# A change to a kernel

A Trainium2 kernel in Tile. Each change is traced through the code before it is run; then its result is given, and at the end why.

## The inputs

From the reference program:

~~~python
D_MODEL = 1024
BATCH = 1
SEQ = 256
DEPTH = 1
GRID_W = 64
CTX_LEN = 256
N_MIXERS = 2
MIXER_DELTA = 0
MIXER_HYENA = 1
N_DELTA_LAYERS = (DEPTH - MIXER_DELTA + N_MIXERS - 1) // N_MIXERS
N_HYENA_LAYERS = (DEPTH - MIXER_HYENA + N_MIXERS - 1) // N_MIXERS
EPS = 1e-6
DN_HEAD_DIM = 128
DN_HEADS = D_MODEL // DN_HEAD_DIM
DN_INNER = DN_HEADS * DN_HEAD_DIM
DN_CONV = 5
DN_CHUNK = 64
DN_CHUNK_LOG2 = 6
DN_PROJ = 4 * DN_INNER + 4 * DN_HEADS
HY_WIDTH = D_MODEL
HY_SHORT = 3
HY_BANDS = 16
HY_EMB = 1 + 2 * HY_BANDS
HY_FF = 64
HY_FAST = 0.3
HY_SLOW = 1.5
HY_TARGET = 1e-2
PEER_HEADS = 8
PEER_NKEYS = 128
PEER_EXPERTS = PEER_NKEYS * PEER_NKEYS
PEER_DK = 256
PEER_TOPK = 16
PEER_BLOCK = 128
DEPTH_2 = 2
D_MIX = D_MODEL
SSD_WIDTH = D_MIX // 2
SSD_HEAD_DIM = 64
SSD_HEADS = SSD_WIDTH // SSD_HEAD_DIM
SSD_GROUPS = 2
SSD_STATE = 64
SSD_CONV = 4
SSD_CONV_DIM = SSD_WIDTH + 2 * SSD_GROUPS * SSD_STATE
SSD_CHUNK = 128
DT_MIN = 0.001
DT_MAX = 0.1
HGRN_WIDTH = D_MIX // 4
def setup_inputs(seed=0):
    out = dict(first_inputs(seed))
    for name, value in second_inputs(seed + 1).items():
        if name != "x":
            out[name + "_2"] = value
    return out
def setup_inputs(seed=0):
    import zlib
    import numpy as np
    out = dict(_drawn_inputs(seed))
    spreads = {}
    factors = {'norm_g': 3.61,
     'dn_norm_g': 5.266,
     'norm_mix_g_2': 3.36,
     'norm_ffn_g_2': 3.298,
     'final_norm_g_2': 2.896,
     'conv_b_2': 6.155,
     'ssd_d_2': 2.807,
     'ssd_norm_g_2': 5.566,
     'hgrn_lower_bounds_2': 6.656,
     'hgrn_norm_g_2': 8.0,
     'b_grp_2': 6.705,
     'b_exp_2': 5.292}
    for name, (base, spread) in spreads.items():
        noise = np.random.default_rng([zlib.crc32(name.encode()), seed]).standard_normal(out[name].shape)
        drawn = base * np.exp(spread * noise) if base else spread * noise
        out[name] = jnp.asarray(drawn.astype(out[name].dtype))
    for name, factor in factors.items():
        out[name] = (out[name] * factor).astype(out[name].dtype)
    return out
~~~

## The kernel

This version passes the check below. Parts that the changes do not touch are left out, as marked.

~~~python
from contextlib import ExitStack
import numpy as np
import concourse.bass as bass
import concourse.tile as tile
from concourse import mybir
F32 = mybir.dt.float32
F32R = mybir.dt.float32r
BF16 = mybir.dt.bfloat16
U32 = mybir.dt.uint32
AF = mybir.ActivationFunctionType
ALU = mybir.AluOpType
PSUM = bass.MemoryType.PSUM
EPS = 1e-6
D = 1024
KC = 8
NH = 8
# ... lines 17 to 21 left out
class Ker:
    def __init__(self, tc, a, out):
        self.tc, self.nc, self.a, self.out = tc, tc.nc, a, out
    def split_w(self, raw, pool, bufs, tag, eng="gpsimd"):
        nc = self.nc
        hi = pool.tile(list(raw.shape), F32R, name=tag + "h", bufs=bufs)
        lo = pool.tile(list(raw.shape), F32R, name=tag + "l", bufs=bufs)
        nc.scalar.activation(hi[:], raw, AF.Copy)
        e = nc.gpsimd if eng == "gpsimd" else nc.vector
        e.tensor_tensor(lo[:], raw, hi[:].bitcast(F32), ALU.subtract)
        return hi, lo
    def mm3(self, out, L, R, first, last):
        mm = self.nc.tensor.matmul
        mm(out, L[0], R[0], start=first, stop=False)
        mm(out, L[0], R[1], start=False, stop=False)
        mm(out, L[1], R[0], start=False, stop=last)
    def consts(self, st):
# ... lines 39 to 60 left out
        self.dram = st.enter_context(tc.tile_pool(name="scr", bufs=1, space=bass.MemoryType.DRAM))
        self.x = cp.tile([128, 2, D], F32, name="x")
    def sm(self, name):
        o, n = self.so[name]
        return self.small[:, o:o + n]
# ... lines 66 to 68 left out
        ps = pp.tile([128, 512], F32, name="adaps")
# ... lines 70 to 96 left out
    def gate_bcast(self, key, chunk, dst):
        t, g = divmod(2 * chunk, 4)
        d = self.ada_rows[key, t][:]
        self.nc.sync.dma_start(dst, bass.AP(tensor=d.tensor, offset=d.offset + g * 512, ap=[[0, 128], [1, 1024]]))
# ... lines 101 to 106 left out
    def norm_T(self, xt, ntile, st_pool, pt, g_cols, sh_cols, dst):
        nc = self.nc
        ss = st_pool.tile([128, ntile], F32, name="nss")
# ... lines 110 to 112 left out
        rs = self.rstd(st_pool, ss[:], ntile, 1.0 / D, EPS, "nrs")
# ... lines 114 to 121 left out
    def delta(self):
        tc, nc, a = self.tc, self.nc, self.a
        st = ExitStack()
        sp = st.enter_context(tc.tile_pool(name="d_s", bufs=1))
# ... lines 126 to 129 left out
        s1 = ExitStack()
        with s1:
            cx = s1.enter_context(tc.tile_pool(name="d_cx", bufs=1))
            pa = s1.enter_context(tc.tile_pool(name="d0_pa", bufs=1, space=PSUM))
            pp = s1.enter_context(tc.tile_pool(name="d0_pp", bufs=2, space=PSUM))
            pt = s1.enter_context(tc.tile_pool(name="d0_pt", bufs=2, space=PSUM))
            self.delta_in(cx, sp, ap_, pa, pp, pt)
        wp = st.enter_context(tc.tile_pool(name="d_w", bufs=2))
        wk = st.enter_context(tc.tile_pool(name="d_k", bufs=1))
        bp = st.enter_context(tc.tile_pool(name="d_b", bufs=1))
        pa = st.enter_context(tc.tile_pool(name="d_pa", bufs=1, space=PSUM))
        pt = st.enter_context(tc.tile_pool(name="d_pt", bufs=2, space=PSUM))
        pd = st.enter_context(tc.tile_pool(name="d_pd", bufs=5, space=PSUM))
        self.wp, self.wk, self.bp, self.pt, self.pd = wp, wk, bp, pt, pd
# ... lines 144 to 175 left out
    def delta_in(self, cx, sp, ap_, pa, pp, pt):
# ... lines 177 to 183 left out
        for s, src in ((0, xt), (1, ct)):
            gc = cx.tile([128, KC], F32, name=f"gcol{s}")
            nc.vector.scalar_tensor_tensor(gc[:], self.col("a", s, 1), 1.0, self.sm("norm_g0"), ALU.add, ALU.mult)
            def dst(k, ps, g, sh, s=s):
                sl = slice(s * 256, s * 256 + 256)
# ... lines 189 to 192 left out
        self.H = (self.hhi, self.hlo)
# ... lines 194 to 196 left out
        ps = pp.tile([128, 512], F32, name="pp")
# ... lines 198 to 230 left out
    def proj(self, ci, ntok):
        nc = self.nc
        raw = self.wp.tile([128, KC, 128], F32, name="dw")
        nc.sync.dma_start(raw[:], self.a["dn_w"][ci])
        W = self.split_w(raw[:], self.wp, 2, "dws")
        ps = self.pd.tile([128, 512], F32, name="pd")
# ... lines 237 to 239 left out
    def conv_silu2(self, ps, ci, ntok):
        nc, wk = self.nc, self.wk
# ... lines 242 to 250 left out
        acc = wk.tile([128, 528], F32, name="cacc", bufs=2)
# ... lines 252 to 268 left out
    def l2(self, tp, nb, extra, dst):
        nc, wk = self.nc, self.wk
        ss = wk.tile([128, 4], F32, name="l2ss", bufs=2)
        junk = wk.tile([128, 128], F32, name="junk")
        for b in range(nb):
            nc.scalar.activation(junk[:], tp[:, b, :], AF.Square, accum_out=ss[:, b:b + 1])
        rs = self.rstd(wk, ss[:, 0:nb], nb, extra, 4 * EPS * extra, "l2rs")
# ... lines 276 to 282 left out
    def gmul(self, out, in0, in1):
        self.nc.gpsimd.tensor_tensor(out, in0, in1, ALU.mult)
    def head_k(self, h, A, a0):
        nc, wk, bp, pd = self.nc, self.wk, self.bp, self.pd
# ... lines 287 to 323 left out
    def head_vq(self, h):
        nc, wk, bp, pd = self.nc, self.wk, self.bp, self.pd
# ... lines 326 to 333 left out
        qT = wk.tile([128, 2, 128], F32, name="qT")
# ... lines 335 to 346 left out
        nc, wk, pd = self.nc, self.wk, self.pd
# ... lines 348 to 391 left out
    def delta_out(self):
        nc, a, wk, wp, bp, pd, pt = self.nc, self.a, self.wk, self.wp, self.bp, self.pd, self.pt
        gs = bp.tile([128, 3, D], F32, name="gs", tag="A")
        for j in range(8):
            raw = wp.tile([128, KC, 128], F32, name="dw")
            nc.sync.dma_start(raw[:], a["dn_w"][24 + j])
            W = self.split_w(raw[:], wp, 2, "dws")
# ... lines 399 to 401 left out
            gT = wk.tile([128, 256], F32, name="gT", tag="w512", bufs=6)
# ... lines 403 to 408 left out
            self.gmul(gj, gj, self.sm("dn_norm_g").unsqueeze(1).to_broadcast([128, 2, 128]))
        yy = bp.tile([128, 2, KC, 256], F32R, name="yy", tag="Y")
        yh, yl = yy[:, 0], yy[:, 1]
        ss = wk.tile([128, 16], F32, name="oss")
        junk = wk.tile([128, 128], F32, name="junk")
        for h in range(NH):
            for b in range(2):
                nc.scalar.activation(junk[:], self.o[:, h, b, :], AF.Square, accum_out=ss[:, h * 2 + b:h * 2 + b + 1])
            rs = self.rstd(wk, ss[:, h * 2:h * 2 + 2], 2, 4.0 / 128, 4 * EPS, "ors")
            y = wk.tile([128, 2, 128], F32, name="yg", tag="w512", bufs=6)
            for b in range(2):
                nc.vector.scalar_tensor_tensor(y[:, b, :], self.o[:, h, b, :], rs[:, b:b + 1],
# ... lines 421 to 425 left out
            nc.scalar.activation(yh[:, h, :], f, AF.Copy)
            nc.vector.tensor_tensor(yl[:, h, :], f, yh[:, h, :].bitcast(F32), ALU.subtract)
        gt = gs[:, 2, :]
        self.gate_bcast("a", 2, gt)
        nc.sync.dma_start(self.x[:], a["x"].rearrange("b (i p) d -> p (b i) d", p=128))
        acc = [pd.tile([128, 512], F32, name="pd") for _ in range(4)]
        for k in range(KC):
            raw = wp.tile([128, D], F32, name="dw")
            nc.sync.dma_start(raw[:], a["dn_w_out"][0, k * 128:(k + 1) * 128, :])
            raw = raw[:].rearrange("p (k c) -> p k c", k=KC)
            W = [w[:].rearrange("p k c -> p (k c)") for w in self.split_w(raw, wp, 2, "dws")]
            for i in range(2):
                for j in range(2):
                    self.mm3(acc[i * 2 + j][:], [y[:, k, i * 128:(i + 1) * 128] for y in (yh, yl)],
                             [w[:, j * 512:(j + 1) * 512] for w in W], k == 0, k == KC - 1)
        self.nw = 6
        self.residual(acc, gt, wk)
        tap(nc, "h1", self.x[:])
    def residual(self, acc, gt, wk):
        nc = self.nc
        for i in range(2):
            for j in range(2):
                sl = slice(j * 512, (j + 1) * 512)
                t = wk.tile([128, 512], F32, name="rest", tag="w512", bufs=self.nw)
                nc.vector.tensor_mul(t[:], acc[i * 2 + j][:], gt[:, sl])
                nc.vector.tensor_add(self.x[:, i, sl], self.x[:, i, sl], t[:])
    def softplus(self, pool, out, x, shape):
        nc = self.nc
        e = pool.tile(shape, F32, name="sp_e")
        s = pool.tile(shape, F32, name="sp_s")
        p = pool.tile(shape, F32, name="sp_p")
# ... lines 457 to 469 left out
    def blk_inverse(self, A, Y):
        nc, bp, wk, pd, pt = self.nc, self.bp, self.wk, self.pd, self.pt
        L = bp.tile([128, 32, 32], F32, name="Lt")
# ... lines 473 to 481 left out
        for j in range(31):
# ... lines 483 to 486 left out
            nc.vector.tensor_tensor(po, L[:, j, j + 1:32].unsqueeze(2).to_broadcast([128, n, m]),
                                    T[:, j, 0:m].unsqueeze(1).to_broadcast([128, n, m]), ALU.mult)
# ... lines 489 to 493 left out
        for q in range(8):
# ... lines 495 to 497 left out
            for v in range(2):
# ... lines 499 to 501 left out
                nc.scalar.activation(P5[lo], ps[lo, :, 0:32], AF.Copy)
            for v in range(2):
# ... lines 504 to 506 left out
                nc.scalar.activation(Y[lo, P0:P0 + 4, hi], ps[lo, :, 32:64], AF.Copy, scale=-1.0)
# ... lines 508 to 511 left out
            nc.scalar.activation(X6[:], tp[0:64, :, 0:64], AF.Copy)
# ... lines 513 to 516 left out
            nc.scalar.activation(P6[:], ps[0:64, :, 0:64], AF.Copy)
            for p in range(4):
                mm(ps[0:64, p, 64:128], X6[:, p, :], P6[:, p, :], start=True, stop=True)
            nc.scalar.activation(Y[0:64, P0:P0 + 4, 64:128], ps[0:64, :, 64:128], AF.Copy, scale=-1.0)
            if q % 2 == 1:
                tp = pt.tile([128, 4, 128], F32, name="tp")
                for p in range(4):
                    nc.tensor.transpose(tp[:, p, :], Y[:, P0 + p, :], self.ident)
                nc.scalar.activation(Y[:, P0:P0 + 4, :], tp[:], AF.Copy)
    def peer(self):
        tc, nc, a = self.tc, self.nc, self.a
        st = ExitStack()
# ... lines 529 to 534 stand in the diff
            gc = wk.tile([128, KC], F32, name="pgc", bufs=1)
            nc.vector.scalar_tensor_tensor(gc[:], self.col("a", 0, 4), 1.0, self.sm("norm_g1"), ALU.add, ALU.mult)
            def dst(k, ps, g, sh):
                t = wk.tile([128, 256], F32, name="pnt", bufs=2)
                nc.vector.tensor_scalar(t[:], ps, g, sh, ALU.mult, ALU.add)
# ... lines 540 to 580 stand in the diff
                fx = wk.tile([128, 2, 16], F32, name="tf")
                for p in range(2):
                    self.top16(sc[:, i, p, :], v[:, p, :], ix[:, p, :], wk, 128)
                nc.gpsimd.tensor_copy(fx[:], ix[:])
                cand = wk.tile([128, 16, 16], F32, name="cand", bufs=1)
                nc.vector.tensor_tensor(cand[:], v[:, 0, :].unsqueeze(2).to_broadcast([128, 16, 16]),
                                        v[:, 1, :].unsqueeze(1).to_broadcast([128, 16, 16]), ALU.add)
                pos = wk.tile([128, 16], U32, name="pos")
                self.top16(cand[:].rearrange("p a b -> p (a b)"), top[:, i, h, :], pos[:], wk, 256)
                ab = wk.tile([128, 2, 16], U32, name="ab")
                abf = wk.tile([128, 2, 16], F32, name="abf")
                nc.vector.tensor_scalar(ab[:, 0, :], pos[:], 4, None, ALU.logical_shift_right)
                nc.vector.tensor_scalar(ab[:, 1, :], pos[:], 15, None, ALU.bitwise_and)
                nc.vector.tensor_copy(abf[:], ab[:])
                for p in range(2):
                    oh = wk.tile([128, 16, 16], F32, name="oh", bufs=1)
                    nc.vector.tensor_tensor(oh[:], iota16.unsqueeze(1).to_broadcast([128, 16, 16]),
# ... lines 598 to 607 stand in the diff
            nc.vector.tensor_reduce(z[:], e[:], mybir.AxisListType.X, ALU.add)
            nc.vector.reciprocal(z[:], z[:])
            nc.vector.tensor_tensor(e[:], e[:], z[:].unsqueeze(2).to_broadcast([128, NH, 16]), ALU.mult)
            tp = pt.tile([128, 4, 128], F32, name="tp")
# ... lines 612 to 630 stand in the diff
        nc.vector.max(v[:, 0:8], src)
        nc.vector.max_index(ix[:, 0:8], v[:, 0:8], src)
# ... lines 633 to 693 stand in the diff
        self.cm = st.enter_context(tc.tile_pool(name="l_c", bufs=1))
        self.mw = st.enter_context(tc.tile_pool(name="l_mw", bufs=2))
        c2 = self.cm.tile([128, a["const2"].shape[1]], F32, name="const2")
        nc.sync.dma_start(c2[:], a["const2"])
        self.lmask = [c2[:, i * 128:(i + 1) * 128].bitcast(U32) for i in range(8)]
        self.DM = [c2[:, 1024 + i * 512:1024 + (i + 1) * 512].rearrange("p (h t) -> p h t", h=4) for i in range(2)]
        self.cosT = c2[:, 2048:2112].rearrange("p (i f) -> p i f", i=2)
        self.sinT = c2[:, 2112:2176].rearrange("p (i f) -> p i f", i=2)
        lb = self.sm("hgrn_lb").rearrange("p (l c) -> p l c", l=2)
        t = self.cm.tile([128, 8, 2], F32, name="lbt")
        V = nc.vector
        V.tensor_max(t[:, 0], lb[:, 0], lb[:, 1])
        for l in range(2):
            V.tensor_sub(t[:, 1 + l], lb[:, l], t[:, 0])
        nc.scalar.activation(t[:, 1:3], t[:, 1:3], AF.Exp)
        V.tensor_add(t[:, 3], t[:, 1], t[:, 2])
        V.reciprocal(t[:, 3], t[:, 3])
        for l in range(2):
            V.tensor_mul(t[:, 1 + l], t[:, 1 + l], t[:, 3])
        V.tensor_sub(t[:, 4], t[:, 1], t[:, 1])
        V.tensor_add(t[:, 5], t[:, 1], t[:, 2])
        V.tensor_sub(t[:, 5], t[:, 5], t[:, 1])
        self.fc = self.cm.tile([128, 2, 2, 2], F32, name="fc")
        for l in range(2):
            V.tensor_scalar(self.fc[:, l, 0], t[:, 4 + l], -0.5, 0.5, ALU.mult, ALU.add)
            V.tensor_scalar(self.fc[:, l, 1], t[:, 4 + l], 0.5, 0.5, ALU.mult, ALU.add)
        for l in range(2):
            self.mixer(l)
            self.moe(l)
        with ExitStack() as s1:
            wp = s1.enter_context(tc.tile_pool(name="f_w", bufs=1))
# ... lines 725 to 731 stand in the diff
        tc, nc, a = self.tc, self.nc, self.a
        st = ExitStack()
        sp = st.enter_context(tc.tile_pool(name="m_s", bufs=1))
        wp = st.enter_context(tc.tile_pool(name="m_w", bufs=2))
        wk = st.enter_context(tc.tile_pool(name="m_k", bufs=2))
        pt = st.enter_context(tc.tile_pool(name="m_pt", bufs=2, space=PSUM))
        pd = st.enter_context(tc.tile_pool(name="m_pd", bufs=6, space=PSUM))
        s2 = sp.tile([128, SM2_W], F32, name="small2")
        nc.sync.dma_start(s2[:], a["small2"][l])
# ... lines 741 to 743 left out
        hh = sp.tile([128, KC, 256], F32R, name="mh")
        hl = sp.tile([128, KC, 256], F32R, name="ml")
        self.mod_norm(key, S2("norm_mix"), 0, hh, hl, wk, pt)
        H = (hh, hl)
        pdt = lambda: pd.tile([128, 512], F32, name="pd")
        def chan(ci):
            raw = wp.tile([128, KC, 128], F32, name="mw")
            nc.sync.dma_start(raw[:], a["w2_c"][l, ci])
            W = self.split_w(raw[:], wp, 2, "mws")
            ps = pdt()
            for k in range(KC):
                self.mm3(ps[:, 0:256], [w[:, k, :] for w in W], [h[:, k, :] for h in H], k == 0, k == KC - 1)
            return ps
        def tokm(gi):
            ps = [pdt() for _ in range(2)]
            for kc in range(4):
                raw = wp.tile([128, 2, 512], F32, name="mw")
                nc.sync.dma_start(raw[:], a["w2_t"][l, gi, kc])
                W = [w[:].rearrange("p k c -> p (k c)").rearrange("p (k c) -> p k c", k=2) for w in
                     self.split_w(raw[:].rearrange("p k c -> p (k c)").rearrange("p (k c) -> p k c", k=KC), wp, 2, "mws")]
                for k in range(2):
                    for i in range(2):
                        self.mm3(ps[i][:], [h[:, kc * 2 + k, i * 128:(i + 1) * 128] for h in H],
                                 [w[:, k, :] for w in W], kc + k == 0, kc * 2 + k == KC - 1)
            return ps
        ymix = sp.tile([128, 2, D], F32, name="ymix")
        with ExitStack() as s3:
            hp = s3.enter_context(tc.tile_pool(name="m_h", bufs=1))
            hg = self.hgrn_scores(l, chan, sp, hp, wk, pd)
        lp = st.enter_context(tc.tile_pool(name="m_l", bufs=1))
        dps = chan(0)
        dtT = wk.tile([8, 256], F32, name="dtT")
        nc.scalar.activation(dtT[:], dps[0:8, 0:256], AF.Copy)
# ... lines 777 to 782 left out
        for i in range(2):
            nc.scalar.activation(vi[:, i, :], g1[i][:, 0:256], AF.Copy)
# ... lines 785 to 790 left out
        for i in range(2):
            nc.scalar.activation(rv[:, i, :], g3[i][:, 0:256], AF.Copy)
# ... lines 793 to 800 left out
        yh, yl = hh, hl
        for k in range(KC):
# ... lines 803 to 806 left out
            nc.scalar.activation(yh[:, k, :], f, AF.Copy)
            nc.vector.tensor_tensor(yl[:, k, :], f, yh[:, k, :].bitcast(F32), ALU.subtract)
        gt = lp.tile([128, D], F32, name="gmix")
        self.gate_bcast(key, 2, gt[:])
        acc = [pdt() for _ in range(4)]
        for k in range(KC):
            raw = wp.tile([128, D], F32, name="mw")
            nc.sync.dma_start(raw[:], a["w_out_2"][l, k * 128:(k + 1) * 128, :])
            W = [w[:].rearrange("p k c -> p (k c)") for w in
                 self.split_w(raw[:].rearrange("p (k c) -> p k c", k=KC), wp, 2, "mws")]
            for i in range(2):
                for j in range(2):
                    self.mm3(acc[i * 2 + j][:], [y[:, k, i * 128:(i + 1) * 128] for y in (yh, yl)],
                             [w[:, j * 512:(j + 1) * 512] for w in W], k == 0, k == KC - 1)
        self.nw = 8
        self.residual(acc, gt, wk)
        tap(nc, f"xm{l}", self.x[:])
        st.close()
    def mod_norm(self, key, gcol, c0, hh, hl, wk, pt):
# ... lines 826 to 828 left out
        def dst(k, ps, g, sh):
            t = wk.tile([128, 256], F32, name="mnt", tag="w256", bufs=4)
            nc.vector.tensor_scalar(t[:], ps, g, sh, ALU.mult, ALU.add)
            nc.scalar.activation(hh[:, k, :], t[:], AF.Copy)
            nc.vector.tensor_sub(hl[:, k, :], t[:], hh[:, k, :].bitcast(F32))
        with ExitStack() as s2:
            n1 = s2.enter_context(self.tc.tile_pool(name="m_n", bufs=1))
            self.norm_T(self.x, 2, n1, pt, gc, self.col(key, 0, c0), dst)
    def silu2(self, dst, src, wk):
        nc = self.nc
        n = src.shape[-1]
        t = wk.tile([128, 512], F32, name="sil", tag="w512", bufs=8)
        nc.scalar.activation(t[:, 0:n], src, AF.Tanh, scale=0.5)
        nc.vector.scalar_tensor_tensor(dst, t[:, 0:n], 1.0, src, ALU.add, ALU.mult)
    def conv4(self, ps, j, sp, wk, S2):
# ... lines 844 to 846 left out
        nc.scalar.activation(z[:, 3:259], ps[:, 0:256], AF.Copy)
        w = S2("conv_w")[:, j * 4:j * 4 + 4]
        acc = wk.tile([128, 256], F32, name="c4a", tag="w256", bufs=4)
        nc.vector.tensor_scalar(acc[:], z[:, 0:256], w[:, 0:1], S2("conv_b")[:, j:j + 1], ALU.mult, ALU.add)
        for t in range(1, 4):
            nc.vector.scalar_tensor_tensor(acc[:], z[:, t:t + 256], w[:, t:t + 1], acc[:], ALU.mult, ALU.add)
        s = sp.tile([128, 256], F32, name=f"xbc{j}")
        self.silu2(s[:], acc[:], wk)
        return s
    def hgrn_scores(self, l, chan, sp, hp, wk, pd):
# ... lines 857 to 878 left out
        acc = sp.tile([128, 2, 2, 2, 128], F32, name="hsc")
# ... lines 880 to 928 left out
    def hgrn_ret_out(self, l, hg, vi, sg, qkT, rv, rg, ymix, sp, wk, pd, S2):
        nc = self.nc
        acc, off = hg
        rs = sp.tile([128, 3, 2, 2, 128], F32, name="rsc")
# ... lines 933 to 941 left out
        for i in range(2):
# ... lines 943 to 953 left out
            ss = wk.tile([128, 8], F32, name="oss")
# ... lines 955 to 963 left out
    def ssd(self, l, dtT, xbc, sz, ymix, sp, wk, pt, pd, S2):
# ... lines 965 to 977 left out
        ps = pd.tile([128, 512], F32, name="pd")
# ... lines 979 to 996 left out
        ps = [pd.tile([128, 3, 128], F32, name="pd") for _ in range(2)]
# ... lines 998 to 1005 left out
        for i in range(2):
# ... lines 1007 to 1032 left out
            ss = wk.tile([128, 2], F32, name="sss")
            junk = wk.tile([128, 256], F32, name="sjunk", tag="w256", bufs=4)
            for g in range(2):
                nc.scalar.activation(junk[:], yf[:, g * 256:g * 256 + 256], AF.Square, accum_out=ss[:, g:g + 1])
            rs = self.rstd(wk, ss[:], 2, 1.0 / 256, 4 * EPS, "srs")
            for g in range(2):
                gs = slice(g * 256, g * 256 + 256)
                nc.vector.scalar_tensor_tensor(ymix[:, i, gs], yf[:, gs], rs[:, g:g + 1], S2("ssd_g")[:, gs],
                                               ALU.mult, ALU.mult)
    def moe(self, l):
        tc, nc, a = self.tc, self.nc, self.a
        st = ExitStack()
        sp = st.enter_context(tc.tile_pool(name="x_s", bufs=1))
        wk = st.enter_context(tc.tile_pool(name="x_k", bufs=2))
# ... lines 1047 to 1050 left out
        gt = sp.tile([128, D], F32, name="gffn")
        self.gate_bcast(key, 5, gt[:])
        wr = sp.tile([128, KC, 36], F32, name="wr")
        nc.sync.dma_start(wr[:], a["w2_r"][l])
        xh = sp.tile([128, 2, D], F32R, name="xh")
        xl = sp.tile([128, 2, D], F32R, name="xl")
# ... lines 1057 to 1060 left out
        W = sp.tile([128, 2, 32], F32, name="Wc")
        R = sp.tile([128, 2, 32], F32, name="Rk")
        cnt = sp.tile([128, 32], F32, name="cnt")
        s1 = ExitStack()
        with s1:
            pt = s1.enter_context(tc.tile_pool(name="x_pt", bufs=2, space=PSUM))
            pr = s1.enter_context(tc.tile_pool(name="x_pr", bufs=2, space=PSUM))
            n1 = s1.enter_context(tc.tile_pool(name="x_n", bufs=1))
            lps = pr.tile([36, 256], F32, name="lps")
            def dst(k, ps, g, s):
# ... lines 1071 to 1073 left out
            xn = self.norm_T(self.x, 2, n1, pt, gc, sh, dst)
            nc.scalar.activation(xh[:], xn[:], AF.Copy)
            nc.vector.tensor_sub(xl[:], xn[:], xh[:].bitcast(F32))
            lt = n1.tile([36, 256], F32, name="lt")
            nc.scalar.activation(lt[:], lps[:], AF.Copy)
# ... lines 1079 to 1082 left out
            nc.vector.tensor_add(lg[:], tp[:, 0:2, 0:36], S2("b_r").unsqueeze(1).to_broadcast([128, 2, 36]))
            tap(nc, f"lg{l}", lg[:])
            for i in range(2):
                self.route(lg[:, i, :], E[:, i, :], W[:, i, :], n1)
# ... lines 1087 to 1096 left out
        tap(nc, f"W{l}", W[:])
# ... lines 1098 to 1104 left out
        self.moe_round(l, xh, xl, R, W, gc, sh, gt, sp, wk)
        if EXTRA_ROUNDS:
            n = nc.values_load(nr[0:1, 0:1], min_val=0, max_val=3)
            with tc.For_i(0, n, 1):
                nc.vector.tensor_scalar(R[:], R[:], -64.0, None, ALU.add)
                self.moe_round(l, xh, xl, R, W, gc, sh, gt, sp, wk)
        tap(nc, f"xo{l}", self.x[:])
        st.close()
    def route(self, lg, E, W, n1):
        nc = self.nc
        V = nc.vector
        t = lambda n, w, dt=F32: n1.tile([128, w], dt, name=n)
        iota = self.sm("iota")
        g8 = t("g8", 8)
        V.memset(g8[:], -3.0e38)
        V.tensor_copy(g8[:, 0:4], lg[:, 0:4])
        m8, i8, gi = t("m8", 8), t("i8", 8, U32), t("gi", 8)
        V.max(m8[:], g8[:])
        V.max_index(i8[:], m8[:], g8[:])
        V.tensor_copy(gi[:], i8[:])
        e4, z = t("e4", 4), t("z4", 2)
        V.tensor_scalar(e4[:], lg[:, 0:4], m8[:, 0:1], None, ALU.subtract)
        nc.scalar.activation(e4[:], e4[:], AF.Exp, accum_out=z[:, 0:1])
        V.reciprocal(z[:, 0:1], z[:, 0:1])
        oh = t("oh4", 4)
        V.tensor_scalar(oh[:], iota[:, 0:4], gi[:, 0:1], None, ALU.is_equal)
        sel = n1.tile([128, 8, 4], F32, name="selg")
        V.tensor_tensor(sel[:], lg[:, 4:36].rearrange("p (g e) -> p e g", g=4), oh[:].unsqueeze(1).to_broadcast([128, 8, 4]),
                        ALU.mult)
        ing = t("ing", 8)
        V.tensor_reduce(ing[:], sel[:], mybir.AxisListType.X, ALU.add)
        V.max(m8[:], ing[:])
        V.max_index(i8[:], m8[:], ing[:])
        ei = t("ei", 8)
        V.tensor_copy(ei[:], i8[:])
        V.scalar_tensor_tensor(ei[:, 0:2], gi[:, 0:1].to_broadcast([128, 2]), 8.0, ei[:, 0:2], ALU.mult, ALU.add)
        w = t("w2", 4)
        V.tensor_scalar(w[:, 0:2], m8[:, 0:2], m8[:, 0:1], None, ALU.subtract)
        nc.scalar.activation(w[:, 0:2], w[:, 0:2], AF.Exp, accum_out=w[:, 2:3])
        V.reciprocal(w[:, 2:3], w[:, 2:3])
        V.tensor_mul(w[:, 2:3], w[:, 2:3], z[:, 0:1])
        V.tensor_scalar(w[:, 0:2], w[:, 0:2], w[:, 2:3], None, ALU.mult)
        a, b = t("ea", 32), t("eb", 32)
        V.tensor_scalar(a[:], iota[:, 0:32], ei[:, 0:1], None, ALU.is_equal)
        V.tensor_scalar(b[:], iota[:, 0:32], ei[:, 1:2], None, ALU.is_equal)
        V.tensor_add(E, a[:], b[:])
        V.tensor_scalar(a[:], a[:], w[:, 0:1], None, ALU.mult)
        V.scalar_tensor_tensor(W, b[:], w[:, 1:2], a[:], ALU.mult, ALU.add)
    def moe_round(self, l, xh, xl, R, W, gc, sh, gt, sp0, wk):
        tc, nc, a = self.tc, self.nc, self.a
        st = ExitStack()
        sp = st.enter_context(tc.tile_pool(name="r_s", bufs=1))
        pw = st.enter_context(tc.tile_pool(name="r_pw", bufs=4, space=PSUM))
        pa = st.enter_context(tc.tile_pool(name="r_pa", bufs=1, space=PSUM))
        acc = [pa.tile([128, 512], F32, name=f"macc{n}") for n in range(4)]
# ... lines 1160 to 1169 stand in the diff
            load(4 * q)
            load(4 * q + 1)
            sel = wk.tile([128, 2, 4, 64], F32R, name="sel")
            sw = wk.tile([128, 2, 4, 64], F32, name="selw")
            for i in range(2):
                nc.vector.tensor_tensor(sel[:, i], iota, R[:, i, 4 * q:4 * q + 4].unsqueeze(2).to_broadcast([128, 4, 64]),
                                        ALU.is_equal)
                self.gmul(sw[:, i], sel[:, i].bitcast(F32),
                          W[:, i, 4 * q:4 * q + 4].unsqueeze(2).to_broadcast([128, 4, 64]))
            xe = wk.tile([128, KC, 256], F32, name="xe")
            for k in range(KC):
                ps = pw.tile([128, 512], F32, name="pw")
                ks = slice(k * 128, (k + 1) * 128)
                for i in range(2):
                    r = sel[:, i].rearrange("p e s -> p (e s)")
# ... lines 1185 to 1187 left out
            for pr in range(2):
# ... lines 1189 to 1210 left out
                nc.scalar.activation(hT[:], tp[:, 0:2, :], AF.Copy)
                ds = wk.tile([128, D], F32, name="ds")
                for n in range(2):
# ... lines 1214 to 1220 left out
                    else:
                        nc.scalar.activation(ds[:, 0:512], ps[:], AF.Copy)
                for i in range(2):
                    for n in range(2):
                        mm(acc[2 * i + n][:], sT[:, i * 128:(i + 1) * 128], ds[:, n * 512:(n + 1) * 512],
                           start=e0 == 0, stop=e0 == 30)
        self.nw = 2
        self.residual(acc, gt, wk)
        st.close()
SMALL = [("norm_g0", 8), ("dn_conv", 120), ("a_log", 16), ("dt_bias", 16), ("dn_norm_g", 128), ("norm_g1", 8), ("iota", 128), ("hgrn_lb", 4)]
# ... lines 1231 to 1240 left out
def layout(inp):
# ... lines 1242 to 1250 left out
    sm = {
# ... lines 1252 to 1254 left out
        "norm_g1": colv(f["norm_g"][0, 1]), "iota": bc(i.astype(np.float32)),
        "hgrn_lb": f["hgrn_lower_bounds_2"].reshape(2, 2, 128).transpose(2, 0, 1).reshape(128, 4),
    }
    o["small"] = c(np.concatenate([sm[n] for n, _ in SMALL], 1))
    for n in ("x", "ctx", "ada_w", "ada_b", "w_ada_2", "b_ada_2", "dn_w_out", "peer_v", "final_g", "w_out_2", "final_norm_g_2"):
        o[n] = f[n]
    o["peer_wq"] = c(f["peer_w_q"][0].reshape(8, 128, 16, 128).transpose(2, 1, 0, 3))
    o["peer_keys"] = c(f["peer_keys"][0].reshape(16, 128, 128).transpose(2, 0, 1))
    o["peer_u"] = c(f["peer_u"][0].reshape(128, 128, 8, 128).transpose(0, 3, 2, 1))
# ... lines 1264 to 1267 left out
    for l in range(2):
# ... lines 1269 to 1275 left out
        s2.append(np.concatenate([d[n] for n, _ in SM2], 1))
# ... lines 1277 to 1291 left out
    st = [1280] + [1544, 1672, 1288, 1416] + [512 + 128 * t for t in range(6)]
# ... lines 1293 to 1296 left out
    gu = np.concatenate([f["w_gate_2"], f["w_up_2"]], -1)
# ... lines 1298 to 1321 left out
~~~

## The check

Each version is built for the chip and then run in the instruction-level simulator with its race detector on. The run must end, and the outputs must be finite and agree with the reference within bounds. A version can fail by a data race, a semaphore race, a deadlock, NaN or inf, wrong values, a read of memory that it has not written, or a refusal by the build. The simulator fills memory that was never written with NaN and refuses most reads of bytes that still belong to an earlier tile. Tile gives a tile its slot at its first write; tiles of one tag take their slots in the order in which the code first writes them, while other ready work may be reordered; a deadlock over slots is found when the kernel is built.

## Change 1, to the kernel above

~~~diff
--- before.py
+++ after.py
@@ -529,6 +529,10 @@
         sp = st.enter_context(tc.tile_pool(name="p_s", bufs=1))
         hh = sp.tile([128, KC, 256], F32R, name="ph")
         hl = sp.tile([128, KC, 256], F32R, name="pl")
+        H = (hh, hl)
+        self.ewp = wp = st.enter_context(tc.tile_pool(name="e_w", bufs=3))
+        self.nraw, self.nspl = 0, 0
+        self.xd = self.dram.tile([128, 2, D], F32, name="xd")
         with ExitStack() as s1:
             wk = s1.enter_context(tc.tile_pool(name="p_n", bufs=1))
             pt = s1.enter_context(tc.tile_pool(name="p_npt", bufs=2, space=PSUM))
@@ -540,41 +544,69 @@
                 nc.scalar.activation(hh[:, k, :], t[:], AF.Copy)
                 nc.vector.tensor_sub(hl[:, k, :], t[:], hh[:, k, :].bitcast(F32))
             self.norm_T(self.x, 2, wk, pt, gc, self.col("a", 0, 3), dst)
+            nc.sync.dma_start(self.xd[:], self.x[:])
         gp = st.enter_context(tc.tile_pool(name="p_G", bufs=1))
         G = gp.tile([128, 128, 256], F32, name="G")
-        with ExitStack() as s1:
-            wk = s1.enter_context(tc.tile_pool(name="p_k", bufs=2))
-            pt = s1.enter_context(tc.tile_pool(name="p_pt", bufs=2, space=PSUM))
-            self.peer_route(s1, wk, pt, (hh, hl), G)
-        with ExitStack() as s1:
-            self.peer_experts(s1, (hh, hl), G)
+        ek = st.enter_context(tc.tile_pool(name="e_k", bufs=1))
+        self.eph = st.enter_context(tc.tile_pool(name="e_ph", bufs=3, space=PSUM))
+        self.eG_, self.eH, self.ek = G, H, ek
+        n = self.peer_route(G)
+        self.peer_experts(st, G, n)
         st.close()
-    def peer_route(self, st, wk, pt, H, G):
+    def rawt(self):
+        n = self.nraw % 3
+        self.nraw += 1
+        if n < 2:
+            return self.x[:, n, :]
+        return self.ewp.tile([128, D], F32, name="raw", bufs=1)[:]
+    def esplit(self, src, eng):
+        raw = self.rawt()
+        self.nc.sync.dma_start(raw if len(src.shape) == 2 else raw.rearrange("p (k c) -> p k c", k=KC), src)
+        return [w[:] for w in self.split_w(raw, self.ewp, 3, "es", eng)]
+    def hidden(self, W):
+        ps = self.eph.tile([128, 256], F32, name="hps")
+        W = [w.rearrange("p (k c) -> p k c", k=KC) for w in W]
+        for k in range(KC):
+            self.mm3(ps[:], [w[:, k, :] for w in W], [x[:, k, :] for x in self.eH], k == 0, k == KC - 1)
+        return ps
+    def utile(self, i, tb, eng):
+        nc, G = self.nc, self.eG_
+        ps = self.hidden(self.esplit(self.a["peer_u"][i], eng))
+        if tb < 256:
+            nc.scalar.activation(G[:, i, tb:256], ps[:, tb:256], AF.Gelu)
+        if tb:
+            h = self.ek.tile([128, 256], F32, name="eh", bufs=1)
+            nc.scalar.activation(h[:, 0:tb], ps[:, 0:tb], AF.Gelu)
+            nc.vector.tensor_mul(G[:, i, 0:tb], h[:, 0:tb], G[:, i, 0:tb])
+    def peer_route(self, G):
         tc, nc, a = self.tc, self.nc, self.a
+        st = ExitStack()
         kp = st.enter_context(tc.tile_pool(name="p_r", bufs=1))
-        ps_p = st.enter_context(tc.tile_pool(name="p_ps", bufs=2, space=PSUM))
-        ps_s = st.enter_context(tc.tile_pool(name="p_ss", bufs=2, space=PSUM))
-        ps_g = st.enter_context(tc.tile_pool(name="p_sg", bufs=2, space=PSUM))
-        top = kp.tile([128, 2, NH, 16], F32, name="top")
-        sel = [kp.tile([128, 2, NH, 16], F32, name=f"sel{p}") for p in range(2)]
+        pt = st.enter_context(tc.tile_pool(name="p_pt", bufs=1, space=PSUM))
+        idT = [kp.tile([128, 256], F32, name=f"idT{p}") for p in range(2)]
+        gT = kp.tile([128, 256], F32, name="gaT")
+        nu = 0
+        s1 = ExitStack()
+        wk = s1.enter_context(tc.tile_pool(name="p_k", bufs=2))
+        ps_s = s1.enter_context(tc.tile_pool(name="p_ss", bufs=2, space=PSUM))
+        top = wk.tile([128, 2, NH, 16], F32, name="top", bufs=1)
+        sel = [wk.tile([128, 2, NH, 16], F32, name=f"sel{p}", bufs=1) for p in range(2)]
         iota16 = self.sm("iota")[:, 0:16]
-        for h in range(NH):
+        scores = {}
+        def query(h):
             ss = ps_s.tile([128, 2, 2, 128], F32, name="ss")
-            kt = wk.tile([128, 2, 128], F32, name="kt")
+            kt = wk.tile([128, 2, 128], F32, name="kt", bufs=1)
             nc.sync.dma_start(kt[:], a["peer_keys"][:, 2 * h:2 * h + 2, :])
             for p in range(2):
-                raw = wk.tile([128, KC, 128], F32, name="qw")
-                nc.sync.dma_start(raw[:], a["peer_wq"][2 * h + p])
-                W = self.split_w(raw[:], wk, 2, "qws")
-                ps = ps_p.tile([128, 256], F32, name="qps")
-                for k in range(KC):
-                    self.mm3(ps[:], [w[:, k, :] for w in W], [x[:, k, :] for x in H], k == 0, k == KC - 1)
-                qT = wk.tile([128, 256], F32, name="qTs")
+                ps = self.hidden(self.esplit(a["peer_wq"][2 * h + p], "gpsimd"))
+                qT = wk.tile([128, 256], F32, name="qTs", bufs=1)
                 nc.scalar.activation(qT[:], ps[:], AF.Copy)
                 for i in range(2):
                     nc.tensor.matmul(ss[:, i, p, :], qT[:, i * 128:(i + 1) * 128], kt[:, p, :], start=True, stop=True)
-            sc = wk.tile([128, 2, 2, 128], F32, name="sc")
-            nc.scalar.activation(sc[:], ss[:], AF.Copy)
+            scores[h] = ss
+        def choose(h):
+            sc = wk.tile([128, 2, 2, 128], F32, name="sc", bufs=1)
+            nc.scalar.activation(sc[:], scores[h][:], AF.Copy)
             for i in range(2):
                 v = wk.tile([128, 2, 16], F32, name="tv")
                 ix = wk.tile([128, 2, 16], U32, name="ti")
@@ -598,10 +630,17 @@
                                             abf[:, p, :].unsqueeze(2).to_broadcast([128, 16, 16]), ALU.is_equal)
                     self.gmul(oh[:], oh[:], fx[:, p, :].unsqueeze(1).to_broadcast([128, 16, 16]))
                     nc.vector.tensor_reduce(sel[p][:, i, h, :], oh[:], mybir.AxisListType.X, ALU.add)
-        idT = [kp.tile([128, 256], F32, name=f"idT{p}") for p in range(2)]
-        gT = kp.tile([128, 256], F32, name="gaT")
+        query(0)
+        query(1)
+        for h in range(NH):
+            choose(h)
+            for _ in range(3):
+                self.utile(nu, 0, "gpsimd")
+                nu += 1
+            if h + 2 < NH:
+                query(h + 2)
         for i in range(2):
-            e = wk.tile([128, NH, 16], F32, name="ge")
+            e = wk.tile([128, NH, 16], F32, name="ge", bufs=1)
             z = wk.tile([128, NH], F32, name="gz")
             nc.vector.tensor_tensor(e[:], top[:, i], top[:, i, :, 0:1].to_broadcast([128, NH, 16]), ALU.subtract)
             nc.scalar.activation(e[:], e[:], AF.Exp)
@@ -612,19 +651,31 @@
             for n, (src, dstT) in enumerate(((sel[0][:, i], idT[0]), (sel[1][:, i], idT[1]), (e[:], gT))):
                 nc.tensor.transpose(tp[:, n, :], src.rearrange("p h s -> p (h s)"), self.ident)
                 nc.vector.tensor_copy(dstT[:, i * 128:(i + 1) * 128], tp[:, n, :])
+        s1.close()
         tap(nc, "idT0", idT[0][:])
         tap(nc, "idT1", idT[1][:])
         tap(nc, "gaT", gT[:])
-        iota = self.sm("iota")
+        wk = st.enter_context(tc.tile_pool(name="p_o", bufs=2))
+        ps_g = st.enter_context(tc.tile_pool(name="p_sg", bufs=2, space=PSUM))
+        iota = self.sm("iota").unsqueeze(1).to_broadcast([128, 4, 128])
         for t0 in range(0, 256, 4):
+            b = lambda t: t[:, t0:t0 + 4].unsqueeze(2).to_broadcast([128, 4, 128])
+            o1 = wk.tile([128, 4, 128], F32, name="o1")
+            o2 = wk.tile([128, 4, 128], F32, name="o2")
+            nc.vector.tensor_tensor(o1[:], iota, b(idT[0]), ALU.is_equal)
+            self.gmul(o1[:], o1[:], b(gT))
+            nc.vector.tensor_tensor(o2[:], iota, b(idT[1]), ALU.is_equal)
             gp = ps_g.tile([128, 4, 128], F32, name="gp")
-            for t in range(t0, t0 + 4):
-                o2 = wk.tile([128, 128], F32, name="o2", bufs=4)
-                nc.vector.tensor_scalar(o2[:], iota, idT[1][:, t:t + 1], None, ALU.is_equal)
-                o1 = wk.tile([128, 128], F32, name="o1", bufs=4)
-                nc.vector.tensor_scalar(o1[:], iota, idT[0][:, t:t + 1], gT[:, t:t + 1], ALU.is_equal, ALU.mult)
-                nc.tensor.matmul(gp[:, t - t0, :], o2[:], o1[:], start=True, stop=True)
-            nc.scalar.activation(G[:, :, t0:t0 + 4].rearrange("p e t -> p t e"), gp[:], AF.Copy)
+            for t in range(4):
+                nc.tensor.matmul(gp[:, t, :], o2[:, t, :], o1[:, t, :], start=True, stop=True)
+            g = G[:, :, t0:t0 + 4].rearrange("p e t -> p t e")
+            nc.vector.tensor_tensor(g[:, :, 0:nu], g[:, :, 0:nu], gp[:, :, 0:nu], ALU.mult)
+            nc.scalar.activation(g[:, :, nu:128], gp[:, :, nu:128], AF.Copy)
+            if t0 % 16 == 12:
+                self.utile(nu, t0 + 4, "gpsimd" if t0 % 32 == 12 else "vector")
+                nu += 1
+        st.close()
+        return nu
     def top16(self, src, v, ix, wk, n):
         nc = self.nc
         s = wk.tile([128, 256], F32, name="mrs", bufs=1)
@@ -633,61 +684,54 @@
         nc.vector.match_replace(s[:, 0:n], v[:, 0:8], src, -3.0e38)
         nc.vector.max(v[:, 8:16], s[:, 0:n])
         nc.vector.max_index(ix[:, 8:16], v[:, 8:16], s[:, 0:n])
-    def peer_experts(self, st, H, G):
+    def peer_experts(self, st, G, nu):
         tc, nc, a = self.tc, self.nc, self.a
-        wp = st.enter_context(tc.tile_pool(name="e_w", bufs=3))
-        wk = st.enter_context(tc.tile_pool(name="e_k", bufs=2))
-        ps_h = st.enter_context(tc.tile_pool(name="e_ph", bufs=2, space=PSUM))
         ps_y = st.enter_context(tc.tile_pool(name="e_py", bufs=1, space=PSUM))
+        wk = st.enter_context(tc.tile_pool(name="e_c", bufs=2))
         acc = [ps_y.tile([128, 512], F32, name=f"y{n}") for n in range(4)]
         NT = 128
-        for i in range(NT):
-            ur = wp.tile([128, KC, 128], F32, name="ur", tag="raw", bufs=4)
-            nc.sync.dma_start(ur[:], a["peer_u"][i])
-            U = self.split_w(ur[:], wp, 3, "es", "gpsimd" if i % 2 else "vector")
-            vr = wp.tile([128, KC, 128], F32, name="vr", tag="raw", bufs=4)
-            nc.sync.dma_start(vr[:].rearrange("p k c -> p (k c)"), a["peer_v"][0, i * 128:(i + 1) * 128, :])
-            V = [w[:].rearrange("p k c -> p (k c)") for w in self.split_w(vr[:], wp, 3, "es", "vector")]
-            ps = ps_h.tile([128, 256], F32, name="hps")
-            for k in range(KC):
-                self.mm3(ps[:], [u[:, k, :] for u in U], [x[:, k, :] for x in H], k == 0, k == KC - 1)
-            h = wk.tile([128, 256], F32, name="eh", bufs=1)
-            nc.scalar.activation(h[:], ps[:], AF.Gelu)
-            nc.vector.tensor_mul(h[:], h[:], G[:, i, :])
+        nv = 0
+        def vtile(i, first, last):
+            V = self.esplit(a["peer_v"][0, i * 128:(i + 1) * 128, :], "vector")
             ch = wk.tile([128, 256], F32R, name="ech")
             cl = wk.tile([128, 256], F32R, name="ecl")
-            nc.vector.tensor_copy(ch[:], h[:])
-            nc.vector.tensor_sub(cl[:], h[:], ch[:].bitcast(F32))
+            nc.vector.tensor_copy(ch[:], G[:, i, :])
+            nc.vector.tensor_sub(cl[:], G[:, i, :], ch[:].bitcast(F32))
             for t in range(2):
                 for d in range(2):
                     self.mm3(acc[2 * t + d][:], [c[:, t * 128:(t + 1) * 128] for c in (ch, cl)],
-                             [v[:, d * 512:(d + 1) * 512] for v in V], i == 0, i == NT - 1)
-        self.after_peer(acc, wp, wk)
-    def after_peer(self, acc, wp, wk):
-        nc = self.nc
-        gt = wp.tile([128, D], F32, name="gt2", tag="raw", bufs=4)
-        self.gate_bcast("a", 5, gt[:])
+                             [v[:, d * 512:(d + 1) * 512] for v in V], first, last)
+        for i in range(NT):
+            if nu < NT:
+                self.utile(nu, 256, "gpsimd")
+                nu += 1
+            vtile(i, i == 0, i == NT - 1)
+        self.after_peer(acc, G, self.ek)
+    def after_peer(self, acc, G, wk):
+        nc = self.nc
+        pl = lambda n: G[:, n * 4:n * 4 + 4, :].rearrange("p a b -> p (a b)")
+        nc.sync.dma_start(self.x[:], self.xd[:])
+        gt, fg = pl(0), pl(1)
+        self.gate_bcast("a", 5, gt)
+        self.row_bcast(fg, self.a["final_g"])
         for i in range(2):
             for j in range(2):
                 sl = slice(j * 512, (j + 1) * 512)
-                t = wp.tile([128, 512], F32, name="rest", tag="raw", bufs=4)
-                nc.vector.tensor_mul(t[:], acc[i * 2 + j][:], gt[:, sl])
-                nc.vector.tensor_add(self.x[:, i, sl], self.x[:, i, sl], t[:])
-        fg = wp.tile([128, D], F32, name="fg", tag="raw", bufs=4)
-        self.row_bcast(fg[:], self.a["final_g"])
-        self.rms_rows(self.x, fg, wp, wk, self.x, "raw", 4)
+                t = pl(2 + i)[:, sl]
+                nc.vector.tensor_mul(t, acc[i * 2 + j][:], gt[:, sl])
+                nc.vector.tensor_add(self.x[:, i, sl], self.x[:, i, sl], t)
+        self.rms_rows(self.x, fg, pl(4), wk, self.x)
         tap(nc, "x1", self.x[:])
     def row_bcast(self, dst, row):
         self.nc.sync.dma_start(dst, bass.AP(tensor=row.tensor, offset=row.offset, ap=[[0, 128], [1, D]]))
-    def rms_rows(self, src, g, wp, wk, dst, tag, bufs):
+    def rms_rows(self, src, g, junk, wk, dst):
         nc = self.nc
         ss = wk.tile([128, 2], F32, name="fss")
-        junk = wp.tile([128, D], F32, name="fjunk", tag=tag, bufs=bufs)
         for i in range(2):
-            nc.scalar.activation(junk[:], src[:, i, :], AF.Square, accum_out=ss[:, i:i + 1])
+            nc.scalar.activation(junk, src[:, i, :], AF.Square, accum_out=ss[:, i:i + 1])
         rs = self.rstd(wk, ss[:], 2, 1.0 / D, EPS, "frs")
         for i in range(2):
-            nc.vector.scalar_tensor_tensor(dst[:, i, :], src[:, i, :], rs[:, i:i + 1], g[:], ALU.mult, ALU.mult)
+            nc.vector.scalar_tensor_tensor(dst[:, i, :], src[:, i, :], rs[:, i:i + 1], g, ALU.mult, ALU.mult)
     def second(self):
         tc, nc, a = self.tc, self.nc, self.a
         st = ExitStack()
@@ -725,7 +769,8 @@
             fg = wp.tile([128, D], F32, name="fg2")
             self.row_bcast(fg[:], a["final_norm_g_2"])
             ot = wp.tile([128, 2, D], F32, name="ot")
-            self.rms_rows(self.x, fg, wp, wp, ot, "fj", 1)
+            fj = wp.tile([128, D], F32, name="fj")
+            self.rms_rows(self.x, fg[:], fj[:], wp, ot)
             nc.sync.dma_start(self.out.rearrange("b (i p) d -> p (b i) d", p=128), ot[:])
         st.close()
     def mixer(self, l):
@@ -1160,10 +1205,12 @@
         mm = nc.tensor.matmul
         iota = self.sm("iota")[:, 0:64].unsqueeze(1).to_broadcast([128, 4, 64])
         wt = {}
+        mw2 = st.enter_context(tc.tile_pool(name="r_mw", bufs=2))
         def load(e):
-            gu = self.mw.tile([128, KC, 512], F32, name="wgu")
+            mw = mw2 if e % 4 >= 2 else self.mw
+            gu = mw.tile([128, KC, 512], F32, name="wgu")
             nc.sync.dma_start(gu[:], a["w2_gu"][l, e])
-            dn = self.mw.tile([128, 2, D], F32, name="wdn")
+            dn = mw.tile([128, 2, D], F32, name="wdn")
             nc.sync.dma_start(dn[:], a["w2_d"][l, e])
             wt[e] = (gu, dn)
         for q in range(8):
~~~

### Trace

1. Hunks in order.
 - `peer`: pool `e_w` opened early, counters `nraw`/`nspl`, DRAM tile `xd`, a copy of `self.x` into it after `norm_T`, then pools `e_k` and `e_ph` (3 PSUM banks).
 - New `rawt`, `esplit`, `hidden`, `utile`. Staging rotates over `self.x[:, 0, :]`, `self.x[:, 1, :]` and one tile `raw`.
 - `peer_route`: split into `query` and `choose`, with 24 expert tiles between; `p_pt` has 1 bank, `p_ss` 2.
 - Route loop: batched one-hots, G partly multiplied and partly copied, 16 more `utile` calls.
 - `peer_experts`, `after_peer`: `vtile`, x reloaded, planes of G as scratch.
 - `rms_rows` and its call in `second`: junk passed in.
 - `moe_round`: pool `r_mw` for experts with `e % 4 >= 2`.

2. Does x survive its use as staging? `nc.sync.dma_start(self.xd[:], self.x[:])` is traced before the first `rawt`, and a later DMA into `self.x[:, 0, :]` is a write after that read on a tracked tile. `after_peer` issues `nc.sync.dma_start(self.x[:], self.xd[:])`, a read after write on a DRAM tile and a write after the last split that read x. The DMA page says only the completion semaphore orders two such DMAs; Tile generates the semaphores for tracked tiles, and both ends are named through tiles. No printed line between reads the old x.

3. `rawt` by hand. Calls 0, 1, 2 give x row 0, x row 1 and tile `raw`; call 3 gives row 0 again. That refill follows the hi activation and the lo subtract of call 0. Call 5 allocates `raw` with `bufs=1` and needs call 2's two readers, both earlier in the code and needing nothing later. No slot cycle. `esh`/`esl` have three slots each, and one pair serves one `hidden` or one `vtile`, finished before the pair three calls later.

4. Shapes. `raw` is [128,1024], so `list(raw.shape)` gives 2-D F32R tiles. `peer_u[i]` and `peer_wq[n]` are 3-D [128,8,128], and the raw view is rearranged to match. `peer_v[0, rows, :]` is 2-D and goes in directly. `hidden` views `w` as p k c, so `w[:, k, :]` is [128,128]; `vtile` slices 512 columns. These are the operands of the removed code.

5. PSUM. Choosing: `e_ph` 3 + `p_pt` 1 + `p_ss` 2 = 6 banks. Route loop: 3+1+2 = 6. Experts: 3+4 = 7. All fit in 8. `ss` is 2·2·128·4 = 2048 bytes, one bank; its four matmuls each start and stop, so a cleared bit loses no data.
 `query(0)` and `query(1)` fill both `p_ss` slots. `choose(0)` copies out `scores[0]`, and `query(2)` is traced after it. At h=5 `query(7)` follows `choose(5)`; h=6 and 7 issue none. `tp` with one buffer: the second i waits for three vector copies already traced. It closes.

6. Names. `choose` and `query` close over `wk`, which is rebound to pool `p_o` later, but only after the last call. `nu` is incremented in the function body and not in a nested function, in both users. `peer_route` returns `nu`. Pools close last-in first-out: `s1` (`p_k`, `p_ss`) before `p_o` and `p_sg` open, then `st`.

7. Can G be read before it is written, or get the wrong factor? After `choose`, nu = 24, and G[:, 0:24, 0:256] holds Gelu.
 t0=0: rows 0..23 are multiplied over columns 0..3, rows 24..127 copied. t0=4 and 8 likewise. t0=12: the same, then `utile(24, 16)` writes Gelu into G[:, 24, 16:256] and multiplies columns 0:16, which the four copies wrote. nu = 25.
 t0=16: row 24 is now in `0:nu` and its columns 16..19 hold Gelu.
 Middle, t0=124: 124 % 16 = 12, nu is 31, `utile(31, 128)`.
 Last, t0=252: nu is 39, `utile(39, 256)`; `tb < 256` is false, so `h` times all 256 route columns. nu = 40. Every element gets one route factor and one Gelu factor.

8. Expert tail. i=0: `utile(40, 256)`, then `vtile(0)`. i=87: `utile(127, 256)`. i=88..127: only `vtile`. Row i is always complete, since nu runs ahead by 40. `first` and `last` are i=0 and i=127, and each `acc` owns a bank.

9. Operand legality. `tensor_tensor(g[:, :, 0:nu], ..., gp[:, :, 0:nu])` has one PSUM input, and the PSUM page allows one for VectorE. All three are [128,4,nu]; output and in0 are the same bytes in the same order. `self.gmul(o1[:], o1[:], b(gT))` touches only SBUF, as GpSimd must.
 Could ScalarE's read of `gp[:, :, nu:128]` collide with VectorE's read of the same bank? The Trainium skill's PSUM page counts read against read as a collision. Tile serializes any same-bank pair of two engines within a tensor, and both reads name the tile `gp`. Closed by that.
 Each matmul takes `o2[:, t, :]` as stationary and `o1[:, t, :]` as moving, giving [e2, e1] as before.

10. `after_peer`. `pl(0)`..`pl(4)` cover G rows 0..19, each 4·256 = 1024 columns. Their last readers are the `ch`/`cl` operations of `vtile`, ordered by the tile's history. Planes 2 and 3 hold the products by i, with disjoint halves by j; plane 4 is junk. `fg` is now an AP, and `g` in `rms_rows` is used unindexed; `second` passes `fg[:]` and `fj[:]`. Consistent.

11. SBUF in `peer`. Old route peak: ph/pl 16 KiB, G 128, `qw` and `qws` 24, other tiles about 23. New: 16 + 128 + `e_w` 28 + `eh` 1 + `p_r` 3 + `p_k` about 12 = 188, a little below the old. Route loop: 16+128+28+1+3+8 = 184. Tail: 16+128+28+1+4 = 177. Smaller than what fitted.

12. SBUF in `moe_round`. `r_mw` adds 2·(16+8) = 48 KiB. Printed: x 8, `small` 1.7, `const2` 8.5, `l_mw` 48, `x_s` about 22, `x_k` about 40, `r_mw` 48, near 176 KiB of about 208. Other tiles lie in lines left out, so the total cannot be formed; nothing printed exceeds the limit.
 Slots: experts 4q, 4q+1 use `l_mw`, 4q+2 and 4q+3 use `r_mw`, two slots each. The next `load(4 * q)` is traced after the whole previous q. The loads of the second pair are left out; extra slots only loosen them.

13. Weighing: no fault was followed to a failure. The riskiest new access is the in-place multiply of G while rows move from copied to multiplied; `utile(nu, t0 + 4, ...)` followed by `nu += 1` closes it. Next is x as staging, closed by the `xd` copy and reload. The residual doubt is the unseen remainder of the MoE space sum. The forecast is a pass.

Verdict before the run: it passes the check (chance of passing: 86 in 100).

### Result

The version passed the check.

## Why change 1 passed

A near version deadlocked:

~~~text
DeadlockException: Deadlock detected!
Tile rest_14223 (needed by I-14224, InstTensorTensor from kernel.py::719) is waiting for a slot of tag 'raw' of pool 'e_w' (bufs=1); all of that tag's slots are held by gt2_14221.
Tile mw_14662 (needed by I-14663, InstDMACopy from kernel.py::796) is waiting for a slot of tag 'mw' (without tag= or offset=, a tile's tag is its name) of pool 'm_w' (bufs=2); all of that tag's slots are held by mw_14452, mw_14484.
Tile mwsh_14454 (needed by I-14456, InstActivation from kernel.py::29) is waiting for a slot of tag 'mwsh' (without tag= or offset=, a tile's tag is its name) of pool 'm_w' (bufs=2); all of that tag's slots are held by mwsh_14382, mwsh_14418.
[cut]
~~~

From that version to this one (the hunks that bear on the fault; one other is left out):

~~~diff
--- before.py
+++ after.py
@@ -707,31 +707,30 @@
                 nu += 1
             vtile(i, i == 0, i == NT - 1)
-        self.after_peer(acc, self.ewp, self.ek)
-    def after_peer(self, acc, wp, wk):
-        nc = self.nc
+        self.after_peer(acc, G, self.ek)
+    def after_peer(self, acc, G, wk):
+        nc = self.nc
+        pl = lambda n: G[:, n * 4:n * 4 + 4, :].rearrange("p a b -> p (a b)")
         nc.sync.dma_start(self.x[:], self.xd[:])
-        gt = wp.tile([128, D], F32, name="gt2", tag="raw", bufs=1)
-        self.gate_bcast("a", 5, gt[:])
+        gt, fg = pl(0), pl(1)
+        self.gate_bcast("a", 5, gt)
+        self.row_bcast(fg, self.a["final_g"])
         for i in range(2):
             for j in range(2):
                 sl = slice(j * 512, (j + 1) * 512)
-                t = wp.tile([128, 512], F32, name="rest", tag="raw", bufs=1)
-                nc.vector.tensor_mul(t[:], acc[i * 2 + j][:], gt[:, sl])
-                nc.vector.tensor_add(self.x[:, i, sl], self.x[:, i, sl], t[:])
-        fg = wp.tile([128, D], F32, name="fg", tag="raw", bufs=1)
-        self.row_bcast(fg[:], self.a["final_g"])
-        self.rms_rows(self.x, fg, wp, wk, self.x, "raw", 1)
+                t = pl(2 + i)[:, sl]
+                nc.vector.tensor_mul(t, acc[i * 2 + j][:], gt[:, sl])
+                nc.vector.tensor_add(self.x[:, i, sl], self.x[:, i, sl], t)
+        self.rms_rows(self.x, fg, pl(4), wk, self.x)
         tap(nc, "x1", self.x[:])
     def row_bcast(self, dst, row):
         self.nc.sync.dma_start(dst, bass.AP(tensor=row.tensor, offset=row.offset, ap=[[0, 128], [1, D]]))
-    def rms_rows(self, src, g, wp, wk, dst, tag, bufs):
+    def rms_rows(self, src, g, junk, wk, dst):
         nc = self.nc
         ss = wk.tile([128, 2], F32, name="fss")
-        junk = wp.tile([128, D], F32, name="fjunk", tag=tag, bufs=bufs)
         for i in range(2):
-            nc.scalar.activation(junk[:], src[:, i, :], AF.Square, accum_out=ss[:, i:i + 1])
+            nc.scalar.activation(junk, src[:, i, :], AF.Square, accum_out=ss[:, i:i + 1])
         rs = self.rstd(wk, ss[:], 2, 1.0 / D, EPS, "frs")
         for i in range(2):
-            nc.vector.scalar_tensor_tensor(dst[:, i, :], src[:, i, :], rs[:, i:i + 1], g[:], ALU.mult, ALU.mult)
+            nc.vector.scalar_tensor_tensor(dst[:, i, :], src[:, i, :], rs[:, i:i + 1], g, ALU.mult, ALU.mult)
     def second(self):
         tc, nc, a = self.tc, self.nc, self.a
~~~

The easiest place to break was the scratch of `after_peer`. `rawt` asks for tag `raw` of `e_w` with `bufs=1`, and the near version kept `gt2`, `rest`, `fg` and `fjunk` in that one slot. There `nc.vector.tensor_mul(t[:], acc[i * 2 + j][:], gt[:, sl])` both writes a `rest` tile first and reads `gt2`. `gt2` cannot be released before that multiply, and the multiply cannot start before `gt2` leaves the slot.

The message names the pair: `rest_14223`, needed by I-14224, waits for `raw` (bufs=1), held by `gt2_14221`. The `m_w` waits for `mw` and `mwsh` are likely later work blocked behind it.

In the first kernel the same lines had `tag="raw", bufs=4`, which gave the gate and a product separate slots.

This version takes no new tile there: `gt, fg = pl(0), pl(1)`, `t = pl(2 + i)[:, sl]` and `pl(4)` are planes of G, which already owns its slot. They cover rows 0 to 19, whose last printed readers are the `ch` and `cl` operations of `vtile`, and tracked dependencies order the overwrites. The deciding rule, that a tile waits for a free slot of its tag, comes from the message together with the code.

On a chip. No chip run of this version is shown, and a pass in the simulator leaves that open.

The trace in hindsight. Step 10 decided it: it followed the planes of G to their last readers. It did not ask why `raw` could not serve there; step 3 tested that slot only inside `rawt`. Step 13 ranked the in-place multiply of G as riskiest, while the near run failed at the scratch.

Step 12, "`x_k` about 40": the printed tiles `sel`, `selw`, `xe`, `ds` and `rest` come to 4+4+16+8+4 = 36 KiB, so that sum is near 172, not 176. Step 12 also rested on left-out lines for the MoE space total and the second pair of loads; the pass settles both for the build. The other counts (40 tiles ahead, 188, 184 and 177 KiB, 6 and 7 banks) hold. No second fault was named.

To carry over. When a change cuts the `bufs` of a tag, list every tile still on that tag, and check whether one instruction first writes one of them while reading another: with a single slot that cannot be built. Scratch moved into a dead tile needs its last readers checked instead.
